# A change to a kernel

A Trainium2 kernel in Tile for eight cores. Each change is traced through the code before it is run; then its result is given, and at the end why.

## The inputs

From the reference program:

~~~python
D_MODEL = 1024
BATCH = 1
SEQ = 1024
DEPTH = 1
N_MIXERS = 2
N_FNET_LAYERS = (DEPTH + N_MIXERS - 1) // N_MIXERS
N_SSD_LAYERS = DEPTH // N_MIXERS
LN_EPS = 1e-5
DEEPNORM_ALPHA = (2.0 * DEPTH) ** 0.25
DEEPNORM_BETA = (8.0 * DEPTH) ** -0.25
FN_WIDTH = D_MODEL
FN_GROUPS = 8
FN_GROUP_DIM = FN_WIDTH // FN_GROUPS
SSM_EXPAND = 2
D_INNER = SSM_EXPAND * D_MODEL
HEAD_DIM = 64
N_SSM_HEADS = D_INNER // HEAD_DIM
SSM_GROUPS = 8
HEADS_PER_GROUP = N_SSM_HEADS // SSM_GROUPS
D_STATE = 128
SSM_CONV = 5
CHUNK = 128
CONV_DIM = D_INNER + 2 * SSM_GROUPS * D_STATE
D_IN_PROJ = D_INNER + CONV_DIM + 2 * N_SSM_HEADS
D_FF = 2816
FF_CONV = 3
kernel_name = "bidir_fnet_ssd_hybrid_deepnorm"
~~~

The reference program's inputs, by name, type and shape, before any split over the cores:

~~~text
x: bfloat16 [1, 1024, 1024]
emb_ln_g: bfloat16 [1024]
emb_ln_b: bfloat16 [1024]
fn_w_in: bfloat16 [1, 1024, 1024]
fn_b_in: bfloat16 [1, 1024]
fn_w_out: bfloat16 [1, 1024, 1024]
fn_b_out: bfloat16 [1, 1024]
ssd_w_in: bfloat16 [0, 1024, 6208]
ssd_conv_w: bfloat16 [0, 5, 4096]
ssd_conv_b: bfloat16 [0, 4096]
ssd_a_log_fwd: bfloat16 [0, 32]
ssd_a_log_bwd: bfloat16 [0, 32]
ssd_dt_bias_fwd: bfloat16 [0, 32]
ssd_dt_bias_bwd: bfloat16 [0, 32]
ssd_d: bfloat16 [0, 32]
ssd_norm_g: bfloat16 [0, 2048]
ssd_w_out: bfloat16 [0, 2048, 1024]
ln_tok_g: bfloat16 [1, 1024]
ln_tok_b: bfloat16 [1, 1024]
ff_w_up: bfloat16 [1, 1024, 5632]
ff_conv_w: bfloat16 [1, 3, 5632]
ff_conv_b: bfloat16 [1, 5632]
ff_w_down: bfloat16 [1, 2816, 1024]
ln_ffn_g: bfloat16 [1, 1024]
ln_ffn_b: bfloat16 [1, 1024]
~~~

## The kernel

This version passes the check below.

~~~python
import math
from contextlib import ExitStack
import numpy as np
import ml_dtypes
import concourse.bass as bass
from concourse import mybir
from concourse.libnrt import PhysicalAddress, get_dma_mask_from_physical, logical_to_physical_core_id
BF = mybir.dt.bfloat16
F32 = mybir.dt.float32
ALU = mybir.AluOpType
ACTF = mybir.ActivationFunctionType
ENG = mybir.EngineType
G = [list(range(8))]
ALPHA = 2.0 ** 0.25
EPS = 1e-5
N = 1024
NS = 129
FS = 352
KP = [128, 128, 96]
KO = [0, 4, 1, 5, 2, 6, 3, 7]
PC = [(0, 1), (1, 2), (2, 4), (4, 6), (6, 8)]
def input_shard_spec():
    return {}
def _tables():
    rows = np.zeros((8, 128), np.int64)
    for t in range(8):
        rows[t, 0:64] = 64 * t + np.arange(64)
        rows[t, 64:128] = 961 - 64 * t + np.arange(64)
    rows[0, 127] = 512
    n = rows.reshape(-1)
    tab = np.zeros((8, N, NS), np.float64)
    rs = np.zeros((8, NS), np.float64)
    for c in range(8):
        k = 64 * c + np.arange(64)
        ph = 2 * np.pi * ((n[:, None] * k[None, :]) % N) / N
        tab[c, :, 0:64] = np.cos(ph)
        tab[c, :, 65:129] = np.sin(ph)
    tab[0, :, 64] = np.where(n % 2 == 0, 1.0, -1.0) - 1.0
    rs[0, 0] = N
    rs[0, 64] = -N
    tab /= 32.0
    rs /= 32.0
    t = tab.reshape(8, 8, 128, NS).transpose(0, 2, 1, 3).reshape(8, 128, 8 * NS)
    r = np.broadcast_to(rs[:, None, :], (8, 128, NS))
    t = np.concatenate([t, r], axis=2).reshape(8 * 128, 9 * NS)
    c = np.arange(128)
    ph = 2 * np.pi * ((c[:, None] * c[None, :]) % 128) / 128
    s = 1 / math.sqrt(128.0)
    ct = np.concatenate([np.cos(ph) * s, np.sin(ph) * s, -np.sin(ph) * s, np.eye(128)], axis=1)
    pm = np.concatenate([0.5 * (c[:, None] % 64 == c[None, :] % 64), 0.25 * (c[:, None] % 32 == c[None, :] % 32)],
                        axis=1).astype(np.float32)
    sel = np.zeros((8, 8, 6 * 128 + NS + 8), np.float64)
    sel[:, 0, 0:128] = 1.0
    sel[:, 1, 128:256] = ALPHA
    sel[:, 3, 128:256] = 1.0
    sel[:, 4, 256:384] = 1.0
    sel[:, 5, 384:512] = ALPHA
    sel[:, 6, 512:640] = 1.0
    sel[:, 7, 640:768] = 1.0
    sel[:, 2, 768:768 + NS] = rs
    sel[:, :, 768 + NS:] = np.eye(8)
    bf = ml_dtypes.bfloat16
    return t.astype(bf), ct.astype(bf), pm, sel.reshape(64, -1).astype(bf)
def kernel(tc, ins, outs):
    nc = tc.nc
    V, S, P, T, SY = nc.vector, nc.scalar, nc.gpsimd, nc.tensor, nc.sync
    x = ins["x"][0]
    w_in = ins["fn_w_in"][0]
    w_out = ins["fn_w_out"][0]
    w_up = ins["ff_w_up"][0]
    w_dn = ins["ff_w_down"][0]
    cw = ins["ff_conv_w"][0]
    cb = ins["ff_conv_b"][0]
    out = outs[0][0]
    t_np, ct_np, pm_np, sel_np = _tables()
    seq_tab = nc.inline_tensor(t_np, name="seq_tab")
    ch_tab = nc.inline_tensor(ct_np, name="ch_tab")
    pm_tab = nc.inline_tensor(pm_np, name="pm_tab")
    sel_tab = nc.inline_tensor(sel_np, name="sel_tab")
    def dep(a, b, why):
        tc.add_manual_dep(a.ins, b.ins.name,
                          mybir.DependencyInfo(mybir.DependencyClass.Sync, mybir.DependencyReason.DATA), reason=why)
    with (
        tc.sbuf_pool(name="sb", bufs=1) as sb,
        tc.sbuf_pool(name="wk", bufs=2) as wk,
        tc.sbuf_pool(name="st", bufs=4) as st,
        tc.manual_schedule(),
        ExitStack() as es,
    ):
        tab = sb.tile([128, 9, NS], BF, name="tab")
        ctab = sb.tile([128, 3, 128], BF, name="ctab")
        idt = sb.tile([128, 128], BF, name="idt")
        pmt = sb.tile([128, 2, 128], F32, name="pmt")
        sel = sb.tile([128, 6 * 128 + NS + 9], BF, name="sel")
        xo = sb.tile([128, 1024], BF, name="xo")
        xt = sb.tile([128, 8, 1024], BF, name="xt")
        tabs = sb.tile([128, 8, NS], BF, name="tabs")
        csb = sb.tile([128, NS], BF, name="csb")
        nones = sb.tile([128, 128], BF, name="nones")
        bfix = sb.tile([128, 8, 2], F32, name="bfix")
        rows8 = sb.tile([128, 1024], BF, name="rows8")
        cwt = sb.tile([4, 2, FS], BF, name="cwt")
        wi = sb.tile([128, 8, 1024], BF, name="wi")
        wo = sb.tile([128, 2, 8, 512], BF, name="wo")
        wu = sb.tile([128, 8, 2, FS], BF, name="wu")
        wd = [xt, sb.tile([128, 8, 1024], BF, name="wd1"), sb.tile([128, 6, 1024], BF, name="wd2")]
        dm = sb.tile([128, 512], BF, name="dm")
        mhalf = sb.tile([128, 1], F32, name="mhalf")
        hown = sb.tile([128, 2, 8, 64], BF, name="hown")
        hA = [sb.tile([128, 8, b - a, 64], BF, name=f"hA{i}") for i, (a, b) in enumerate(PC)]
        hB = [sb.tile([128, 8, 4, 64], BF, name=f"hB{i}") for i in range(2)]
        gsend = [[sb.tile([KP[p], 8, 64], BF, name=f"gs{h}{p}") for p in range(3)] for h in range(2)]
        grecv = [[sb.tile([128, 8, 64], BF, name=f"gr{h}{p}") for p in range(2)] for h in range(2)]
        gr4 = [sb.tile([128, 9, 64], BF, name=f"gr4{h}") for h in range(2)]
        gr5 = [sb.tile([128, 11, 64], BF, name=f"gr5{h}") for h in range(2)]
        yb = [[sb.tile([128, 512], BF, name=f"y{p}{gv}") for gv in range(2)] for p in range(2)]
        y45 = [sb.tile([128, 512], BF, name=f"y{i}") for i in (4, 5)]
        wp = sb.tile([128, 8, 192], BF, name="wp")
        cw45 = sb.tile([128, 2, 4], F32, name="cw45")
        wx5 = sb.tile([128, 1], F32, name="wx5")
        tx5 = sb.tile([128, 1], F32, name="tx5")
        ec = sb.tile([128, 9], F32, name="ec")
        q128 = sb.tile([128, 128], F32, name="q128")
        epst = sb.tile([128, 1], F32, name="epst")
        hl = sb.tile([128, 6], F32, name="hl")
        oA = sb.tile([128, 8, 512], BF, name="oA")
        oB = [sb.tile([128, 8, 256], BF, name=f"oB{i}") for i in range(2)]
        g0bc = sb.tile([128, 1024], BF, name="g0bc")
        g2h = sb.tile([128, 512], BF, name="g2h")
        b2h = sb.tile([128, 512], BF, name="b2h")
        g2q = sb.tile([128, 256], BF, name="g2q")
        b2q = sb.tile([128, 256], BF, name="b2q")
        so = sb.tile([128, 2], F32, name="so")
        stall = sb.tile([128, 8, 2], F32, name="stall")
        V.memset(rows8[:].bitcast(F32), 0.0)
        V.memset(sel[:].bitcast(F32), 0.0)
        V.memset(mhalf[:], -0.5)
        V.memset(ec[:], 0.0)
        V.memset(ec[:, 1::3], EPS / ALPHA ** 2)
        V.memset(epst[:], EPS)
        V.memset(q128[:], 1 / 128)
        def load_pair(m, eng=SY):
            eng.dma_start(out=xt[0:64, 2 * m:2 * m + 2, :],
                          in_=x[128 * m:128 * m + 128, :].rearrange("(a p) d -> p a d", p=64))
            if m == 0:
                eng.dma_start(out=xt[64:128, 1, :], in_=x[897:961, :])
                eng.dma_start(out=xt[64:127, 0, :], in_=x[961:1024, :])
                eng.dma_start(out=xt[127:128, 0, :], in_=x[512:513, :])
            else:
                if m == 3:
                    eng.dma_start(out=idt[:], in_=ch_tab[:, 384:512])
                b = 961 - 64 * (2 * m + 1)
                eng.dma_start(out=xt[64:128, 2 * m:2 * m + 2, :][:, ::-1, :],
                              in_=x[b:b + 128, :].rearrange("(a p) d -> p a d", p=64))
        vecs = ["emb_ln_g", "emb_ln_b", "fn_b_in", "fn_b_out", "ln_tok_g", "ln_tok_b", "ln_ffn_g", "ln_ffn_b"]
        def load_row(i):
            src = ins[vecs[i]][:] if i < 2 else ins[vecs[i]][0]
            P.dma_start(out=rows8[i:i + 1, :], in_=src.rearrange("(a b) -> a b", a=1))
        P.dma_start(out=xt[0:64, 2:4, :], in_=x[128:256, :].rearrange("(a p) d -> p a d", p=64))
        for i in range(8):
            load_row(i)
        P.dma_start(out=xt[64:128, 2:4, :][:, ::-1, :], in_=x[769:897, :].rearrange("(a p) d -> p a d", p=64))
        pid = SY.partition_id()
        pida = S.partition_id()
        SY.dma_start(out=xo[0:64, :], in_=x[bass.ds(pid * 64, 64), :])
        SY.dma_start(out=xo[127:128, :], in_=x[bass.ds(1024 - ((pid + 7) % 8 + 1) * 64, 1), :])
        S.dma_start(out=xo[64:127, :], in_=x[bass.ds(961 - pida * 64, 63), :])
        S.preload_act_table_set("sqrt_and_others")
        load_pair(2)
        S.dma_start(out=tab[:], in_=seq_tab[bass.ds(pida * 128, 128), :].rearrange("p (a b) -> p a b", b=NS))
        S.dma_start(out=sel[0:8, 0:6 * 128 + NS + 8], in_=sel_tab[bass.ds(pida * 8, 8), :])
        S.dma_start(out=cwt[0:3, :, :],
                    in_=cw.rearrange("t (g f) -> t g f", g=2)[:, :, bass.ds(pida * FS, FS)])
        S.dma_start(out=cwt[3:4, :, :],
                    in_=cb.rearrange("(a g f) -> a g f", a=1, g=2)[:, :, bass.ds(pida * FS, FS)])
        for m in (3, 0):
            load_pair(m)
        for k in range(8):
            SY.dma_start(out=wi[:, k, :], in_=w_in[k * 128:(k + 1) * 128, :])
        SY.dma_start(out=ctab[:], in_=ch_tab[:, 0:384].rearrange("p (a b) -> p a b", b=128))
        for q in range(4):
            SY.dma_start(out=wo[:, 0, 2 * q:2 * q + 2, :],
                         in_=w_out[q * 256:(q + 1) * 256, 0:512].rearrange("(k p) f -> p k f", p=128))
        for c in range(2):
            for a, b in ((0, 4), (4, 8)) if c == 0 else ((0, 4), (4, 6), (6, 8)):
                SY.dma_start(out=wo[:, 1, a:b, c * 256:(c + 1) * 256],
                             in_=w_out[a * 128:b * 128, 512 + c * 256:768 + c * 256]
                             .rearrange("(k p) f -> p k f", p=128))
        wup = w_up.rearrange("(k p) (g f) -> p k g f", p=128, g=2)
        for k in range(8):
            SY.dma_start(out=wu[:, k, :, :], in_=wup[:, k, :, bass.ds(pid * FS, FS)])
        g2r, b2r = (ins[n][0:1, :] for n in ("ln_ffn_g", "ln_ffn_b"))
        for m, gd, bd in ((64, g2h, b2h), (32, g2q, b2q)):
            for q in range(128 // m):
                for dst, src in ((gd, g2r), (bd, b2r)):
                    SY.dma_start(out=dst[q * m:q * m + m, :],
                                 in_=src[:, q * 8 * m:(q + 1) * 8 * m].to_broadcast([m, 8 * m]))
        SY.dma_start(out=pmt[:], in_=pm_tab[:, :].rearrange("p (a b) -> p a b", a=2))
        V.memset(csb[:], 0.0)
        V.memset(nones[:], -1.0)
        V.memset(oB[0][:].bitcast(F32), 0.0)
        V.memset(dm[:].bitcast(F32), 0.25)
        ident = idt[:]
        def rstd_of(r, ve):
            P.tensor_tensor(r, ve, mhalf[:], ALU.pow)
        sc = sb.tile([128, 8, 8], F32, name="sc")
        scw = sb.tile([128, 6, 4], F32, name="scw")
        YT = sb.tile([128, 8, NS], BF, name="YT")
        HT = sb.tile([128, 9, NS], BF, name="HT")
        fT = sb.tile([128, 8, 128], BF, name="fT")
        r1 = sb.tile([128, 1024], BF, name="r1")
        xoh = sb.tile([128, 1024], BF, name="xoh")
        xh1 = sb.tile([128, 1024], BF, name="xh1")
        rsf = sb.tile([128, 2], F32, name="rsf")
        so6 = st.tile([128, 2, 6], F32, name="s6")
        for i in range(2):
            V.bn_stats(so6[:, i, :], xo[:, i * 512:(i + 1) * 512])
        mvo = st.tile([128, 2], F32, name="mv")
        V.bn_aggr(mvo[:], so6[:].rearrange("p a b -> p (a b)"))
        veo = st.tile([128, 1], F32, name="ve")
        V.tensor_scalar(veo[:], mvo[:, 1:2], EPS, None, ALU.add)
        sob = so[:].bitcast(BF)
        stb = stall[:].rearrange("p a b -> p (a b)").bitcast(BF).rearrange("p (a b) -> p a b", b=4)
        V.tensor_copy(sob[:, 2:3], mvo[:, 0:1])
        V.tensor_tensor(sob[:, 3:4], mvo[:, 0:1], sob[:, 2:3], ALU.subtract)
        with tc.collective(replica_groups=G, shared_outs=[stall[:]], sems=1) as cc:
            rstd_of(so[:, 0:1], veo[:])
            inc = cc.remote_dma_broadcast_einops(stall[:], so[:], remote_sem=cc.sems[0], repeat="R p f -> S p R f")
            cc.wait_inc(cc.sems[0], inc, acquire=[stall[:]])
        shared = [t[:] for t in hA + hB + grecv[0] + grecv[1] + gr4 + gr5 + [oA] + oB]
        cc = es.enter_context(tc.collective(replica_groups=G, shared_outs=shared, sems=22))
        with tc.psum_pool(name="pa", bufs=1) as pa:
            def bank(tag, dt=F32):
                return pa.tile([128, 512 if dt is F32 else 1024], dt, name="b" + tag, tag=tag)
            def warm(dst, n, rhs=None):
                for _ in range(n):
                    T.matmul(dst, dm[:, 0:128], dm[:] if rhs is None else rhs, start=True, stop=True,
                             skip_group_check=True)
            zw = bank("Z0")
            def yslot(t, j):
                return t[j // 3][:, (j % 3) * NS:(j % 3 + 1) * NS]
            def bview(t, n=3):
                return t[:, 0:n * NS].rearrange("p (a c) -> p a c", c=NS)
            def bcast(tag, l, h):
                z = bank(tag)
                T.matmul(z[:], l, rows8[:, h * 512:(h + 1) * 512], start=True, stop=True)
                return z
            warm(zw[:], 9)
            ps1 = bank("H0")
            for k in range(8):
                T.matmul(ps1[:, k * 2:k * 2 + 2], rows8[:, k * 128:(k + 1) * 128], sel[:, 768 + NS:770 + NS],
                         start=True, stop=True, skip_group_check=True)
            z0 = [bcast(t, sel[:, 0:128], h) for h, t in enumerate(("H1", "H2"))]
            z = [bank("Z0"), bank("Z1")]
            T.matmul(z[0][:], sel[:, 128:256], rows8[:, 0:512], start=True, stop=False)
            T.matmul(z[1][:, 0:256], sel[:, 128:256], rows8[:, 512:768], start=True, stop=False)
            Yp = [bank(f"Y{i}") for i in range(3)]
            cps = bank("H0")
            order = [4, 5, 2, 3, 6, 7, 0, 1]
            for i, s in enumerate(order):
                if i in (2, 5):
                    S.activation(tabs[:, s, :], tab[:, s, :], ACTF.Copy, scale=stall[:, s, 0:1])
                else:
                    V.tensor_scalar(tabs[:, s, :], tab[:, s, :], stall[:, s, 0:1], None, ALU.mult)
            V.tensor_scalar(xoh[:], xo[:], mvo[:, 0:1], so[:, 0:1], ALU.subtract, ALU.mult)
            V.tensor_copy(rsf[:], tab[:, 8, 0:65:64])
            V.tensor_copy(sc[:, :, 0:2], ps1[:, 0:16].rearrange("p (a b) -> p a b", b=2))
            for h in range(2):
                S.copy(g0bc[:, h * 512:(h + 1) * 512], z0[h][:])
                V.scalar_tensor_tensor(r1[:, h * 512:(h + 1) * 512], xoh[:, h * 512:(h + 1) * 512], ALPHA,
                                       g0bc[:, h * 512:(h + 1) * 512], ALU.mult, ALU.mult)
            for i, s in enumerate(order):
                for d in range(8):
                    T.matmul(yslot(Yp, d), xt[:, s, d * 128:(d + 1) * 128], tabs[:, s, :],
                             start=(i == 0 and d % 3 == 0), stop=(i == 7), skip_group_check=True)
                if i == 3:
                    for j, q in enumerate(order):
                        T.matmul(cps[0:2, 0:NS], stb[:, q, 2:4], tabs[:, q, :], start=(j == 0), stop=(j == 7))
                    V.tensor_copy(csb[0:2, :], cps[0:2, 0:NS])
                    V.tensor_tensor(csb[32:34, :], cps[0:2, 0:NS], csb[0:2, :], ALU.subtract)
                if i == 6:
                    for d in range(8):
                        T.matmul(yslot(Yp, d), nones[:], csb[:], start=False, stop=False, skip_group_check=True)
            Hp = [bank(f"H{j}") for j in range(3)]
            for c in range(8):
                T.matmul(yslot(Hp, c)[:, 0:65:64], rows8[:, c * 128:(c + 1) * 128], sel[:, 768:833:64],
                         start=(c % 3 == 0), stop=False, skip_group_check=True)
            for j in range(2):
                V.tensor_scalar(bfix[:, :, j], sc[:, :, 1], rsf[:, j:j + 1], None, ALU.mult)
            def yevac(a, b):
                V.tensor_tensor(YT[:, a:b, :], Yp[a // 3][:, a % 3 * NS:(a % 3 + b - a) * NS]
                                .rearrange("p (a c) -> p a c", c=NS),
                                sc[:, a:b, 0:1].to_broadcast([128, b - a, NS]), ALU.mult)
            def yfix(sl):
                V.tensor_tensor(YT[:, sl, 0:65:64], YT[:, sl, 0:65:64], bfix[:, sl, :], ALU.add)
            for d in (3, 4, 5):
                S.activation(YT[:, d, :], yslot(Yp, d), ACTF.Copy, scale=sc[:, d, 0:1])
            yevac(0, 1)
            yfix(slice(0, 1))
            yevac(1, 3)
            yfix(slice(1, 3))
            yfix(slice(3, 6))
            yevac(6, 8)
            yfix(slice(6, 8))
            for zz, cs in ((z[0][:], slice(0, 512)), (z[1][:, 0:256], slice(512, 768))):
                T.matmul(zz, ident, r1[:, cs], start=False, stop=False)
            for k, c in [(k, c) for k in range(6) for c in range(8)] + \
                    [(k, c) for cs in ((0, 1, 2), (3, 4, 5), (6, 7)) for k in range(6, 8) for c in cs]:
                T.matmul(yslot(Hp, c), wi[:, k, c * 128:(c + 1) * 128], YT[:, k, :],
                         start=False, stop=(k == 7), skip_group_check=True)
            S.copy(HT[:, 0:3, :], bview(Hp[0]))
            V.memset(oB[1][:].bitcast(F32), 0.0)
            V.tensor_copy(HT[:, 3:6, :], bview(Hp[1]))
            S.copy(HT[:, 6:8, :], bview(Hp[2], 2))
            fa, fb, fc = (bank(f"Y{i}") for i in range(3))
            f1 = [fa[:, 0:384].rearrange("p (a b) -> p a b", b=64), fc[:, 0:128].rearrange("p (a b) -> p a b", b=64)]
            f2 = [fb[:, 0:384].rearrange("p (a b) -> p a b", b=64),
                  fc[:, 128:256].rearrange("p (a b) -> p a b", b=64)]
            for i, (a, b) in enumerate(((0, 3), (3, 6), (6, 8))):
                o1 = f1[0][:, a:b, :] if i < 2 else f1[1]
                o2 = f2[0][:, a:b, :] if i < 2 else f2[1]
                st1 = i != 1
                T.matmul(o1, ctab[:, 0, :], HT[:, a:b, 0:64], start=st1, stop=False, skip_group_check=True)
                T.matmul(o1, ctab[:, 2, :], HT[:, a:b, 65:129], start=False, stop=True, skip_group_check=True)
                T.matmul(o2, ctab[:, 0, :], HT[:, a:b, 0:64], start=(i == 0), stop=False, skip_group_check=True)
                T.matmul(o2[:, :, 0], ctab[:, 0, :], HT[:, a:b, 64], start=False, stop=False, skip_group_check=True)
                T.matmul(o2, ctab[:, 1, :], HT[:, a:b, 65:129], start=False, stop=True, skip_group_check=True)
            z.append(bank("H0"))
            T.matmul(z[2][:, 0:256], sel[:, 128:256], rows8[:, 768:1024], start=True, stop=False)
            zc = [(z[0][:], slice(0, 512)), (z[1][:, 0:256], slice(512, 768)), (z[2][:, 0:256], slice(768, 1024))]
            T.matmul(zc[2][0], ident, r1[:, zc[2][1]], start=False, stop=False)
            V.tensor_copy(fT[:, 0:6, 0:64], f1[0])
            S.copy(fT[:, 0:6, 64:128], f2[0][:, :, ::-1])
            V.tensor_copy(fT[:, 6:8, 0:64], f1[1])
            V.tensor_copy(fT[:, 6:8, 64:128], f2[1][:, :, ::-1])
            V.memset(oA[:].bitcast(F32), 0.0)
            s6 = st.tile([128, 3, 6], F32, name="s6z")
            for h, (zz, cs) in enumerate(zc):
                for g in range(8):
                    T.matmul(zz, fT[:, g, :], wo[:, int(h > 0), g, slice(cs.start % 512, (cs.stop - 1) % 512 + 1)],
                             start=False, stop=(g == 7))
                V.bn_stats(s6[:, h, :], zz)
            ps2 = bank("Y1", BF)
            for k in range(8):
                T.transpose(ps2[:, k * 8:k * 8 + 8], rows8[0:8, k * 128:(k + 1) * 128], ident[0:8, 0:8])
            ps3 = ps2[:, 64:128]
            for gv in range(2):
                for p in range(2):
                    j = gv * 2 + p
                    T.transpose(ps3[:, j * 4:j * 4 + 4], cwt[0:4, gv, p * 128:p * 128 + 128], ident[0:4, 0:4])
                o = 64 * (1 - gv)
                T.transpose(ps3[o:o + 64, 16:20], cwt[0:4, gv, 256:320], ident[0:4, 0:4])
            for q in range(4):
                T.transpose(ps3[q * 32:q * 32 + 32, 20:24], cwt[0:4, 1 - q % 2, 320:352], ident[0:4, 0:4])
            warm(bank("Y0")[:], 4)
            mv = st.tile([128, 2], F32, name="mv")
            V.bn_aggr(mv[:], s6[:].rearrange("p a b -> p (a b)"))
            sd = st.tile([128, 1], F32, name="sd")
            S.activation(sd[:], mv[:, 1:2], ACTF.Sqrt, bias=epst[:])
            rs_ = st.tile([128, 1], F32, name="rstd")
            V.reciprocal(rs_[:], sd[:])
            V.tensor_copy(sc[:, :, 4:6], ps2[:, 0:64].rearrange("p (a b) -> p a b", b=8)[:, :, 4:6])
            nm = st.tile([128, 1], F32, name="nm")
            V.scalar_tensor_tensor(nm[:], mv[:, 0:1], -1.0, rs_[:], ALU.mult, ALU.mult)
            def xh(eng, zi, a, b):
                zz, cs = zc[zi][0], slice(zc[zi][1].start + a, zc[zi][1].start + b)
                if eng is S:
                    S.activation(xh1[:, cs], zz[:, a:b], ACTF.Identity, scale=rs_[:], bias=nm[:])
                else:
                    V.tensor_scalar(xh1[:, cs], zz[:, a:b], mv[:, 0:1], rs_[:], ALU.subtract, ALU.mult)
            def turn(eng, s, tag):
                tpt = bank(tag, BF)
                k = KO[s]
                T.transpose(tpt[:, 0:128], xh1[:, k * 128:(k + 1) * 128], ident)
                o = hown[:, :, s, :]
                i_ = tpt[:, 0:128].rearrange("p (a b) -> p a b", b=64)
                if eng is S:
                    S.activation(o, i_, ACTF.Identity, scale=sc[:, k, 4:5], bias=sc[:, k, 5:6])
                else:
                    V.tensor_scalar(o, i_, sc[:, k, 4:5], sc[:, k, 5:6], ALU.mult, ALU.add)
            xh(V, 0, 0, 128)
            xh(S, 1, 0, 128)
            xh(V, 0, 128, 256)
            xh(S, 1, 128, 256)
            turn(V, 0, "H1")
            turn(S, 1, "H2")
            turn(V, 2, "Y2")
            turn(V, 3, "Y0")
            xh(V, 0, 256, 512)
            xh(S, 2, 0, 256)
            turn(V, 4, "Z1")
            turn(S, 5, "H1")
            turn(V, 6, "H2")
            turn(S, 7, "Z0")
            S.preload_act_table_set("silu_and_others")
            V.tensor_copy(scw[:, 0:2].rearrange("p a b -> p (a b)"), ps3[:, 0:8])
            V.tensor_scalar(scw[:, 2:4].rearrange("p a b -> p (a b)"), ps3[:, 8:16], 1 / ALPHA, None, ALU.mult)
            V.tensor_copy(cw45[:].rearrange("p a b -> p (a b)"), ps3[:, 16:24])
            V.tensor_scalar(cw45[0:64, 0, :], cw45[0:64, 0, :], 1 / ALPHA, None, ALU.mult)
            for o in (0, 64):
                V.tensor_scalar(cw45[o:o + 32, 1, :], cw45[o:o + 32, 1, :], 1 / ALPHA, None, ALU.mult)
            V.tensor_copy(wx5[0:64], cw45[0:64, 1, 0:1])
            V.tensor_copy(wx5[64:128], cw45[64:128, 1, 2:3])
            for g in range(2):
                V.tensor_copy(wp[:, :, 64 * g:64 * g + 64], wu[:, :, 1 - g, 256:320])
            for g in range(2):
                V.tensor_copy(wp[:, :, 128 + 32 * g:160 + 32 * g], wu[:, :, 1 - g, 320:352])
        with (
            tc.psum_pool(name="pd", bufs=1, reuse_waits="tile") as pd,
            tc.psum_pool(name="pu", bufs=2, reuse_waits="tile") as pu,
        ):
            loc = cc.sems[21]
            ag = []
            for i, (a, b) in enumerate(PC):
                inc = cc.remote_dma_broadcast_einops(hA[i][:], hown[:, 0, a:b, :], remote_sem=cc.sems[i],
                                                     repeat="R p a f -> S p R a f", local_sem=loc)
                ag.append(cc.last_trigger)
                cc.wait_inc(cc.sems[i], inc, acquire=[hA[i][:]])
            for i in range(2):
                inc = cc.remote_dma_broadcast_einops(hB[i][:], hown[:, 1, 4 * i:4 * i + 4, :],
                                                     remote_sem=cc.sems[5 + i], repeat="R p a f -> S p R a f",
                                                     local_sem=loc)
                ag.append(cc.last_trigger)
                cc.wait_inc(cc.sems[5 + i], inc, acquire=[hB[i][:]])
            wdl = []
            wdr = w_dn.rearrange("(r f) d -> f r d", f=FS)
            parts = [(wd[p][:, r, :], w_dn[r * FS + p * 128:r * FS + p * 128 + 128, :])
                     for p in range(2) for r in range(8)]
            parts += [(wd[2][64 * q:64 * q + 64, j:j + 2, :], wdr[256:320, 2 * j + q:2 * j + q + 3:2, :])
                      for j in (0, 2) for q in range(2)]
            parts += [(wd[2][32 * q:32 * q + 32, 4:6, :], wdr[320:352, q:q + 5:4, :]) for q in range(4)]
            for dst, src in parts:
                    d_ = SY.dma_start(out=dst, in_=src)
                    if len(wdl) < 4:
                        dep(d_, ag[6], "weights behind the gather")
                    else:
                        dep(d_, wdl[-4], "short queue, so that the exchanges do not wait")
                    wdl.append(d_)
            acc = [pd.tile([128, 512], F32, name=f"acc{h}") for h in range(3)]
            pstat = pd.tile([128, 512], F32, name="pstat")
            ups = {}
            def rhs_of(h, k):
                s = KO.index(k)
                if h:
                    return hB[s // 4][:, ::-1, s % 4, :]
                i = [i for i, (a, b) in enumerate(PC) if a <= s < b][0]
                return hA[i][:, :, s - PC[i][0], :]
            def up_main(h, p, gvs=(0, 1)):
                if gvs[0] == 0:
                    ups[h, p] = [pu.tile([128, 512], F32, name=f"up{gv}") for gv in range(2)]
                ks = [(k, gv) for k in KO for gv in gvs]
                if h + p:
                    ks = [(k, gv) for gv in gvs for k in range(8)]
                for j, (k, gv) in enumerate(ks):
                    if h + p == 0 and j == 4:
                        down_init(range(2, 4))
                    T.matmul(ups[h, p][gv][:], wu[:, k, gv, p * 128:p * 128 + 128], rhs_of(h, k),
                             start=(k == 0), stop=(k == 7))
            def up4(h):
                ups[h, 4] = pu.tile([128, 512], F32, name="up0")
                for k in range(8):
                    T.matmul(ups[h, 4][:], wp[:, k, 0:128], rhs_of(h, k), start=(k == 0), stop=(k == 7))
            def up5():
                ups[5] = pu.tile([128, 512], F32, name="up1")
                for k in range(8):
                    for h in range(2):
                        o = 64 * (1 - h)
                        T.matmul(ups[5][o:o + 64, :], wp[:, k, 128:192], rhs_of(h, k), start=(k == 0), stop=(k == 7),
                                 skip_group_check=True)
            def halo():
                for c in range(5):
                    for k in range(8):
                        w = wu[:, k, c % 2, c // 2 * 128:c // 2 * 128 + 128] if c < 4 else wp[:, k, 0:128]
                        T.matmul(pstat[:, 8 + c:9 + c], w, hB[KO.index(k) // 4][:, 0, KO.index(k) % 4, 63:64],
                                 start=False, stop=(k == 7), skip_group_check=True)
            def tap(o, i_, w):
                V.scalar_tensor_tensor(o, i_, w, o, ALU.mult, ALU.add)
            def add(o, i_):
                V.tensor_tensor(o, o, i_, ALU.add)
            def act_taps(h, y, u, w, tag):
                S.activation(y[:], u[:], ACTF.Identity, scale=w[:, 1:2], bias=w[:, 3:4])
                t = wk.tile([128, 512], BF, name="tr" + tag)
                S.activation(t[:, 0:511 - h], u[:, 1:512 - h], ACTF.Copy, scale=w[:, 2:3])
                return t
            def evac(h, p):
                return [act_taps(h, yb[p][gv], ups[h, p][gv], scw[:, gv * 2 + p, :], str(gv)) for gv in range(2)]
            def side_taps(h, y, u, w, c, t):
                w0, w2 = w[:, 0:1], w[:, 2:3]
                e = 512 - h
                tap(y[:, 1:e], u[:, 0:e - 1], w0)
                if h == 0:
                    V.tensor_copy(hl[:, c:c + 1], u[:, 511:512])
                    tap(y[:, 511:512], pstat[:, 8 + c:9 + c], w2)
                else:
                    tap(y[:, 511:512], hl[:, c:c + 1], w0)
                    tap(y[:, 0:1], u[:, 511:512], w0)
                    tap(y[:, 511:512], u[:, 0:1], w2)
                add(y[:, 0:e - 1], t[:, 0:e - 1])
            def product(h, gs, sg, y):
                o = gs if h == 0 else gs[:, ::-1, :]
                V.tensor_tensor(o, sg.rearrange("p (a b) -> p a b", b=64), y.rearrange("p (a b) -> p a b", b=64),
                                ALU.mult)
            def a2a(h, p):
                sem = cc.sems[7 + h * 3 + p]
                gs = gsend[h][p]
                if p < 2:
                    moves = [(grecv[h][p][:], gs[:])]
                else:
                    moves = [(gr4[h][64 * q:64 * q + 64, 1 - q:9 - q, :], gs[0:64]) for q in range(2)]
                    moves += [(gr5[h][32 * q:32 * q + 32, 3 - q:11 - q, :], gs[64:96]) for q in range(4)]
                inc = 0
                for dst, src in moves:
                    inc += cc.remote_dma_broadcast_einops(dst, src, remote_sem=sem,
                                                          rearrange="R p S f -> S p R f", local_sem=loc)
                cc.wait_inc(sem, inc, acquire=[d for d, _ in moves])
            def glu(h, p, t):
                sg = wk.tile([128, 512], BF, name="sg")
                for gv in range(2):
                    side_taps(h, yb[p][gv], ups[h, p][gv], scw[:, gv * 2 + p, :], p * 2 + gv, t[gv])
                    if gv == 0:
                        S.activation(sg[:], yb[p][0][:], ACTF.Silu)
                product(h, gsend[h][p][:], sg[:], yb[p][1][:])
                a2a(h, p)
            def evac4(h):
                return act_taps(h, y45[0], ups[h, 4], cw45[:, 0, :], "0")
            def glu4(h, t, between=None):
                y = y45[0]
                side_taps(h, y, ups[h, 4], cw45[:, 0, :], 4, t)
                sg = wk.tile([128, 512], BF, name="sg")
                S.activation(sg[0:64, :], y[64:128, :], ACTF.Silu)
                r = between() if between else None
                product(h, gsend[h][2][0:64], sg[0:64, :], y[0:64, :])
                return r
            def evac5():
                return act_taps(1, y45[1], ups[5], cw45[:, 1, :], "1")
            def glu5(t):
                y, u, w = y45[1], ups[5], cw45[:, 1, :]
                lo, hi = slice(0, 64), slice(64, 128)
                V.tensor_copy(tx5[lo], u[hi, 511:512])
                V.tensor_copy(tx5[hi], u[lo, 511:512])
                tap(y[:, 1:511], u[:, 0:510], w[:, 0:1])
                tap(y[:, 511:512], tx5[:], wx5[:])
                tap(y[lo, 0:1], u[lo, 511:512], w[lo, 0:1])
                tap(y[hi, 510:511], u[hi, 511:512], w[hi, 2:3])
                tap(y[lo, 511:512], u[lo, 0:1], w[lo, 2:3])
                tap(y[hi, 511:512], u[hi, 510:511], w[hi, 0:1])
                add(y[:, 0:510], t[:, 0:510])
                sg = wk.tile([128, 512], BF, name="sg")
                S.activation(sg[64:96, :], y[96:128, :], ACTF.Silu)
                S.activation(sg[0:32, :], y[32:64, :], ACTF.Silu)
                product(0, gsend[0][2][64:96], sg[64:96, :], y[64:96, :])
                product(1, gsend[1][2][64:96], sg[0:32, :], y[0:32, :])
            G2, B2, OO = [g2h, g2q, g2q], [b2h, b2q, b2q], [oA] + oB
            BT = [(0, 0, 64), (1, 32, 32), (1, 0, 32)]
            def down_init(pairs):
                for j in pairs:
                    for b, (h, o, m) in enumerate(BT):
                        n = m // 16
                        for s in (2 * j, 2 * j + 1):
                            q, kk = divmod(KO[s], n)
                            T.matmul(acc[b][q * m:q * m + m, kk * 128:(kk + 1) * 128], hown[:, h, s, o:o + m], ident,
                                     start=(kk == 0), stop=False, skip_group_check=True)
            def down(b, p, rs=None):
                h, o, m = BT[b]
                w = 8 * m
                for r in rs or range(8 if p < 2 else 6):
                    g = grecv[h][p][:, r] if p < 2 else gr4[h][:, 2 * r + 1] if r < 4 else gr5[h][:, 4 * r - 13]
                    for q in range(128 // m):
                        T.matmul(acc[b][q * m:q * m + m, 0:w], g[:, o:o + m], wd[p][:, r, q * w:(q + 1) * w],
                                 start=False, stop=(p == 2 and r == 5), skip_group_check=True)
            def stats(b):
                w = 8 * BT[b][2]
                s6 = st.tile([128, 6], F32, name="s6f")
                V.bn_stats(s6[:], acc[b][:, 0:w])
                mv_ = st.tile([128, 3], F32, name="mvf")
                V.bn_aggr(mv_[:, 0:2], s6[:])
                V.tensor_scalar(mv_[:, 2:3], mv_[:, 0:1], -1.0, None, ALU.mult)
                V.scalar_tensor_tensor(mv_[:, 1:2], mv_[:, 0:1], mv_[:, 0:1], mv_[:, 1:2], ALU.mult, ALU.add)
                return mv_
            def pair(b, mv_):
                T.matmul(pstat[:, 16 + 3 * b:19 + 3 * b], pmt[:, int(b > 0), :], mv_[:], start=False, stop=True,
                         skip_group_check=True)
            def centre(b):
                w = 8 * BT[b][2]
                ms = st.tile([128, 3], F32, name="ms")
                V.tensor_copy(ms[:], pstat[:, 16 + 3 * b:19 + 3 * b])
                m, e2, nm_ = (ms[:, i:i + 1] for i in range(3))
                sd = st.tile([128, 1], F32, name="sd")
                S.activation(sd[:], m, ACTF.Sqrt, bias=e2, scale=nm_)
                rs_ = st.tile([128, 1], F32, name="rstd")
                o = wk.tile([128, 512], F32, name="o")
                V.scalar_tensor_tensor(o[:, 0:w], acc[b][:, 0:w], m, G2[b][:], ALU.subtract, ALU.mult)
                V.reciprocal(rs_[:], sd[:])
                return o, rs_
            def finish(b, o, rs_, c=None):
                w = 8 * BT[b][2]
                cs = slice(0, w) if c is None else slice(c * w // 2, (c + 1) * w // 2)
                V.scalar_tensor_tensor(OO[b][:, 0, cs], o[:, cs], rs_[:], B2[b][:, cs], ALU.mult, ALU.add)
            def send(b):
                oo = OO[b]
                np_ = 4 if b == 2 else 2
                pw = 128 // np_
                for arm in tc.SwitchCoreId([ENG.Pool], n=128):
                    r = arm.logical % 8
                    dst = logical_to_physical_core_id(arm.logical - r, arm.node_id_4)
                    if r:
                        pa_ = PhysicalAddress.from_phys(dst)
                        for i in range(np_):
                            ps = slice(i * pw, i * pw + pw)
                            cc.remote_dma(oo[ps, r, :], oo[ps, 0, :], remote_sem=cc.sems[13 + 2 * b + i],
                                          pid=pa_.pnc, routing_id=pa_.rid,
                                          dma_engine_mask=get_dma_mask_from_physical(int(arm) % 128, dst))
            def gather(b):
                oo = OO[b]
                np_ = 4 if b == 2 else 2
                pw = 128 // np_
                for arm in tc.SwitchCoreId([ENG.Pool, ENG.SP, ENG.Activation], n=128):
                    if arm.logical % 8 == 0:
                        dst = logical_to_physical_core_id(arm.logical, arm.node_id_4)
                        n = sum(bin(get_dma_mask_from_physical(
                            logical_to_physical_core_id(arm.logical + q, arm.node_id_4), dst)).count("1")
                            for q in range(1, 8))
                        cc.wait_entry_barrier(synchronizes=[oo[:]])
                        for i in range(np_):
                            cc.wait_inc(cc.sems[13 + 2 * b + i], n, acquire=[oo[i * pw:i * pw + pw, :, :]])
                        store(b)
                        if b == 2:
                            store_rows()
            def store(b):
                eng = [SY, S]
                if b == 0:
                    for q in range(2):
                        eng[q].dma_start(out=out[0:512, q * 512:q * 512 + 512].rearrange("(r p) f -> p r f", p=64),
                                         in_=oA[q * 64:q * 64 + 64, :, :])
                    return
                n = 32 if b == 2 else 31
                for q in range(4):
                    cs = slice(q * 256, q * 256 + 256)
                    dv = out[512:1024, cs].rearrange("(r p) f -> p r f", p=64)[:, ::-1, :]
                    o0 = 33 if b == 1 else 1
                    eng[q % 2].dma_start(out=dv[o0:o0 + n], in_=oB[b - 1][q * 32:q * 32 + n, :, :])
            def store_rows():
                ov = oB[0][31::32, :, :]
                P.dma_start(out=out[512:513, :].rearrange("r (q f) -> q r f", q=4), in_=ov[:, 0:1, :])
                P.dma_start(out=out[576::64, :].rearrange("r (q f) -> q r f", q=4)[:, ::-1, :], in_=ov[:, 1:8, :])
            T.matmul(pstat[:, 16:25], q128[:], ec[:], start=True, stop=False, skip_group_check=True)
            down_init(range(2))
            up_main(0, 0)
            t00 = evac(0, 0)
            up_main(0, 1, (0,))
            halo()
            up_main(0, 1, (1,))
            glu(0, 0, t00)
            t01 = evac(0, 1)
            up4(0)
            glu(0, 1, t01)
            t04 = evac4(0)
            up5()
            glu4(0, t04)
            t5 = evac5()
            down(0, 0)
            up_main(1, 0)
            glu5(t5)
            a2a(0, 2)
            t10 = evac(1, 0)
            up_main(1, 1)
            glu(1, 0, t10)
            t11 = evac(1, 1)
            up4(1)
            glu(1, 1, t11)
            t14 = evac4(1)
            down(0, 1)
            down(0, 2)
            glu4(1, t14)
            S.preload_act_table_set("sqrt_and_others")
            a2a(1, 2)
            m0 = stats(0)
            down(1, 0)
            down(1, 1, range(4))
            pair(0, m0)
            down(1, 1, range(4, 8))
            finish(0, *centre(0))
            send(0)
            down(1, 2)
            m1 = stats(1)
            down(2, 0)
            down(2, 1, range(5))
            pair(1, m1)
            down(2, 1, range(5, 8))
            finish(1, *centre(1))
            send(1)
            gather(0)
            down(2, 2)
            m2_ = stats(2)
            pair(2, m2_)
            finish(2, *centre(2))
            send(2)
            gather(1)
            gather(2)
            cc.wait_inc(loc, 23 * nc.gpsimd.remote_dma_broadcast_local_sem_inc,
                        acquire_for_writing=[hown[:]] + [g[:] for g in gsend[0] + gsend[1]], block_collective=True)
~~~

## The check

Each version is built for the chip and then run in the instruction-level simulator with its race detector on. The run must end, and the outputs must be finite and agree with the reference within bounds. A version can fail by a data race, a semaphore race, a deadlock, NaN or inf, wrong values, a read of memory that it has not written, or a refusal by the build. The simulator fills memory that was never written with NaN and refuses most reads of bytes that still belong to an earlier tile. Tile gives a tile its slot at its first write; tiles of one tag take their slots in the order in which the code first writes them, while other ready work may be reordered; a deadlock over slots is found when the kernel is built.

## Change 1, to the kernel above

~~~diff
--- before.py
+++ after.py
@@ -187,15 +187,8 @@
                              in_=w_out[a * 128:b * 128, 512 + c * 256:768 + c * 256]
                              .rearrange("(k p) f -> p k f", p=128))
         wup = w_up.rearrange("(k p) (g f) -> p k g f", p=128, g=2)
-        for k in range(8):
+        for k in KO[:6]:
             SY.dma_start(out=wu[:, k, :, :], in_=wup[:, k, :, bass.ds(pid * FS, FS)])
-        g2r, b2r = (ins[n][0:1, :] for n in ("ln_ffn_g", "ln_ffn_b"))
-        for m, gd, bd in ((64, g2h, b2h), (32, g2q, b2q)):
-            for q in range(128 // m):
-                for dst, src in ((gd, g2r), (bd, b2r)):
-                    SY.dma_start(out=dst[q * m:q * m + m, :],
-                                 in_=src[:, q * 8 * m:(q + 1) * 8 * m].to_broadcast([m, 8 * m]))
-        SY.dma_start(out=pmt[:], in_=pm_tab[:, :].rearrange("p (a b) -> p a b", a=2))
         V.memset(csb[:], 0.0)
         V.memset(nones[:], -1.0)
         V.memset(oB[0][:].bitcast(F32), 0.0)
@@ -236,6 +229,8 @@
                 for _ in range(n):
                     T.matmul(dst, dm[:, 0:128], dm[:] if rhs is None else rhs, start=True, stop=True,
                              skip_group_check=True)
+            for tag in ("Y1", "Z1", "H1", "H2", "Y2", "Z0", "Y0", "H0"):
+                bank(tag)
             zw = bank("Z0")
             def yslot(t, j):
                 return t[j // 3][:, (j % 3) * NS:(j % 3 + 1) * NS]
@@ -358,7 +353,10 @@
             sd = st.tile([128, 1], F32, name="sd")
             S.activation(sd[:], mv[:, 1:2], ACTF.Sqrt, bias=epst[:])
             rs_ = st.tile([128, 1], F32, name="rstd")
+            V.tensor_copy(scw[:, 0:2].rearrange("p a b -> p (a b)"), ps3[:, 0:8])
+            V.tensor_scalar(scw[:, 2:4].rearrange("p a b -> p (a b)"), ps3[:, 8:16], 1 / ALPHA, None, ALU.mult)
             V.reciprocal(rs_[:], sd[:])
+            V.tensor_copy(cw45[:].rearrange("p a b -> p (a b)"), ps3[:, 16:24])
             V.tensor_copy(sc[:, :, 4:6], ps2[:, 0:64].rearrange("p (a b) -> p a b", b=8)[:, :, 4:6])
             nm = st.tile([128, 1], F32, name="nm")
             V.scalar_tensor_tensor(nm[:], mv[:, 0:1], -1.0, rs_[:], ALU.mult, ALU.mult)
@@ -368,12 +366,12 @@
                     S.activation(xh1[:, cs], zz[:, a:b], ACTF.Identity, scale=rs_[:], bias=nm[:])
                 else:
                     V.tensor_scalar(xh1[:, cs], zz[:, a:b], mv[:, 0:1], rs_[:], ALU.subtract, ALU.mult)
-            def turn(eng, s, tag):
-                tpt = bank(tag, BF)
+            def turn(eng, s, tpt, c=0):
                 k = KO[s]
-                T.transpose(tpt[:, 0:128], xh1[:, k * 128:(k + 1) * 128], ident)
+                t = tpt[:, c * 128:c * 128 + 128]
+                T.transpose(t, xh1[:, k * 128:(k + 1) * 128], ident)
                 o = hown[:, :, s, :]
-                i_ = tpt[:, 0:128].rearrange("p (a b) -> p a b", b=64)
+                i_ = t.rearrange("p (a b) -> p a b", b=64)
                 if eng is S:
                     S.activation(o, i_, ACTF.Identity, scale=sc[:, k, 4:5], bias=sc[:, k, 5:6])
                 else:
@@ -382,20 +380,19 @@
             xh(S, 1, 0, 128)
             xh(V, 0, 128, 256)
             xh(S, 1, 128, 256)
-            turn(V, 0, "H1")
-            turn(S, 1, "H2")
-            turn(V, 2, "Y2")
-            turn(V, 3, "Y0")
+            turn(V, 0, bank("H1", BF))
+            turn(S, 1, bank("H2", BF))
+            turn(V, 2, bank("Y2", BF))
+            turn(V, 3, bank("Y0", BF))
+            warm(bank("Y1")[:], 2)
             xh(V, 0, 256, 512)
             xh(S, 2, 0, 256)
-            turn(V, 4, "Z1")
-            turn(S, 5, "H1")
-            turn(V, 6, "H2")
-            turn(S, 7, "Z0")
+            tv, ts = bank("Z0", BF), bank("H0", BF)
+            turn(S, 5, ts)
+            turn(V, 4, tv)
+            turn(S, 7, ts, 1)
+            turn(V, 6, tv, 1)
             S.preload_act_table_set("silu_and_others")
-            V.tensor_copy(scw[:, 0:2].rearrange("p a b -> p (a b)"), ps3[:, 0:8])
-            V.tensor_scalar(scw[:, 2:4].rearrange("p a b -> p (a b)"), ps3[:, 8:16], 1 / ALPHA, None, ALU.mult)
-            V.tensor_copy(cw45[:].rearrange("p a b -> p (a b)"), ps3[:, 16:24])
             V.tensor_scalar(cw45[0:64, 0, :], cw45[0:64, 0, :], 1 / ALPHA, None, ALU.mult)
             for o in (0, 64):
                 V.tensor_scalar(cw45[o:o + 32, 1, :], cw45[o:o + 32, 1, :], 1 / ALPHA, None, ALU.mult)
@@ -422,6 +419,18 @@
                                                      local_sem=loc)
                 ag.append(cc.last_trigger)
                 cc.wait_inc(cc.sems[5 + i], inc, acquire=[hB[i][:]])
+            lates = []
+            for k in KO[6:]:
+                lates.append(SY.dma_start(out=wu[:, k, :, :], in_=wup[:, k, :, bass.ds(pid * FS, FS)]))
+            g2r, b2r = (ins[n][0:1, :] for n in ("ln_ffn_g", "ln_ffn_b"))
+            for m, gd, bd in ((64, g2h, b2h), (32, g2q, b2q)):
+                for q in range(128 // m):
+                    for dst, src in ((gd, g2r), (bd, b2r)):
+                        lates.append(SY.dma_start(out=dst[q * m:q * m + m, :],
+                                                  in_=src[:, q * 8 * m:(q + 1) * 8 * m].to_broadcast([m, 8 * m])))
+            lates.append(SY.dma_start(out=pmt[:], in_=pm_tab[:, :].rearrange("p (a b) -> p a b", a=2)))
+            dep(lates[0], ag[1], "behind the first pieces")
+            dep(lates[2], ag[4], "behind the gather")
             wdl = []
             wdr = w_dn.rearrange("(r f) d -> f r d", f=FS)
             parts = [(wd[p][:, r, :], w_dn[r * FS + p * 128:r * FS + p * 128 + 128, :])
@@ -453,6 +462,8 @@
                     ks = [(k, gv) for gv in gvs for k in range(8)]
                 for j, (k, gv) in enumerate(ks):
                     if h + p == 0 and j == 4:
+                        down_init(range(2))
+                    if h + p == 0 and j == 8:
                         down_init(range(2, 4))
                     T.matmul(ups[h, p][gv][:], wu[:, k, gv, p * 128:p * 128 + 128], rhs_of(h, k),
                              start=(k == 0), stop=(k == 7))
@@ -644,7 +655,6 @@
                 P.dma_start(out=out[512:513, :].rearrange("r (q f) -> q r f", q=4), in_=ov[:, 0:1, :])
                 P.dma_start(out=out[576::64, :].rearrange("r (q f) -> q r f", q=4)[:, ::-1, :], in_=ov[:, 1:8, :])
             T.matmul(pstat[:, 16:25], q128[:], ec[:], start=True, stop=False, skip_group_check=True)
-            down_init(range(2))
             up_main(0, 0)
             t00 = evac(0, 0)
             up_main(0, 1, (0,))
~~~

### Trace

1. The hunks, in order.
 - Early loads: the `wu` loop shrinks from `range(8)` to `KO[:6]`. The loads of `g2h`, `b2h`, `g2q`, `b2q` and `pmt` leave this place.
 - PSUM pool `pa`: eight `bank(tag)` calls are added before `zw`, with tags Y1, Z1, H1, H2, Y2, Z0, Y0, H0.
 - Vector queue: the two `scw` ops and the `cw45` copy, all reading `ps3` (bank Y1), move up around `V.reciprocal(rs_...)`.
 - `turn` takes a tile and a column block `c` in place of a tag.
 - Calls: turns 0 to 3 keep H1, H2, Y2, Y0. A `warm` of two matmuls on Y1 is added. Turns 5 and 7 share `ts` (H0), turns 4 and 6 share `tv` (Z0). The old `scw`/`cw45` lines go.
 - After the gathers: `lates` loads `wu` for `KO[6:]`, then the gain and bias tiles, then `pmt`, with two manual dependencies.
 - `up_main`: `down_init(range(2))` now comes at `j == 4`, and `down_init(range(2, 4))` at `j == 8`.
 - The `down_init(range(2))` before `up_main(0, 0)` is removed.

2. Early loads. `KO = [0, 4, 1, 5, 2, 6, 3, 7]`, so `KO[:6]` covers k = 0, 4, 1, 5, 2, 6 and `KO[6:]` covers k = 3, 7. Together these are all eight, each once. Does any reader of `wu[:, 3]` or `wu[:, 7]` stand before the late loads? The readers are `up_main`, `halo` and the `wp` copies. Step 7 takes them.

3. The added `bank(tag)` calls write nothing. Could an unwritten tile hold the only slot of its tag, so that `zw = bank("Z0")` never gets one? A slot is given at the first write, and these eight have no write, so they occupy nothing. The calls fix the order in which the tags are named. What the builder makes of that order is not in the printed lines, and no fault follows from it.

4. The moved Vector ops. `ps3 = ps2[:, 64:128]` is filled by the transposes of `cwt` before `bn_aggr`. Columns 0 to 15 come from four transposes of 4 columns, and 16 to 23 from the `16:20` and `20:24` writes over both halves or four quadrants. Everything read is written. The later in-place scalings of `cw45` still follow its copy. `sc[:, :, 4:6]` is still copied before any `turn` uses it. The new `warm(bank("Y1")[:], 2)` takes the Y1 slot after `ps2`. All readers of `ps2` now stand before it in the code, namely the two `scw` ops, the `cw45` copy and the `sc` copy, so its release can be met. Had `scw` stayed below, the tile would still have had readers after its successor's first write; the move removes that.

5. Shared banks in `turn`. `tv` takes Z0 and `ts` takes H0.
 - Z0 held `z[0]`, last read by `xh(V, 0, 256, 512)`. H0 held `z[2]`, last read by `xh(S, 2, 0, 256)`. Both reads precede the new tiles' first writes.
 - Trip one: `turn(S, 5, ts)` transposes into `ts[:, 0:128]` and ScalarE reads it. Then `turn(V, 4, tv)` does the same through VectorE.
 - Trip three: `turn(S, 7, ts, 1)` writes `ts[:, 128:256]` in the same bank that ScalarE may be reading for slot 5. Is that a bank conflict? The Trainium skill's page on PSUM says that two engines in one bank and quadrant collide even at disjoint columns. Tile tracks same-bank overlap within a tensor and serialises the two engines, so the transpose waits for the read.
 - The flags: the same page says that a 2-byte transpose clears the bank's bits but overwrites and never accumulates. Nothing accumulates in `ts` or `tv`, and the first block has been read. The blocks are 128 elements at byte offsets 0 and 256, so the pairs are aligned.

6. `down_init` at `j == 4` and `j == 8`. For `h + p == 0`, `ks` has 16 entries (k = 0, 0, 4, 4, 1, 1, ...), so both points occur once. Pairs 0 and 1 cover s = 0..3 (k = 0, 4, 1, 5); pairs 2 and 3 cover k = 2, 6, 3, 7. In `acc[0]`, n = 4: k = 0 and k = 4 carry `start` for the two halves, before the other columns. In `acc[1]` and `acc[2]`, n = 2: k = 0, 4, 2, 6 start quadrants 0, 2, 1, 3, each ahead of k = 1, 5, 3, 7. Every `start` still comes first in its region, and `down` comes much later. The `ups` banks are separate tiles. This closes.

7. The readers of `wu`.
 - `up_main(0, 0)` follows the late loads in code order, so its matmuls for k = 3 and 7 wait on them. `halo` follows too.
 - The end of the `pa` block, which lies between the `cw45` hunk and the gather hunk and is not edited, has `V.tensor_copy(wp[:, :, 64 * g:64 * g + 64], wu[:, :, 1 - g, 256:320])` and `V.tensor_copy(wp[:, :, 128 + 32 * g:160 + 32 * g], wu[:, :, 1 - g, 320:352])`. The second axis is the full `:`, hence k = 0..7.
 - Do these copies get the late data? The late loads `SY.dma_start(out=wu[:, k, :, :], ...)` are written after the `pa` block and after the seven gathers. Dependencies follow code order: for the copies, the only earlier writers are the six loads of `KO[:6]`. The late DMA is a later writer of bytes that the copies read, so it is made to wait for the copies, not the reverse.
 - Does anything else write `wu[:, 3]` or `wu[:, 7]` earlier? No memset and no other load names `wu`; it is a `bufs=1` tile with its own name. The hunk counts confirm that the copies stand: the offset goes from minus 3 after the `cw45` hunk to minus 3 at old line 422, so no line was removed between.
 - With g = 0, the first `wp` copy reads `wu[:, 3, 1, 256:320]` and `wu[:, 7, 1, 256:320]`, 64 bf16 elements per partition each, never written. The other three copies read the like.

8. Consequence. The bytes carry the simulator's fill of NaN. They go to `wp[:, 3, :]` and `wp[:, 7, :]`, which feed `halo` for c = 4, `up4` and `up5`. The copies need no wait that could come from the late loads, so they run on every schedule.

9. The remaining dependencies. `lates[0]` waits for `ag[1]` and `lates[2]` for `ag[4]`; `ag` holds seven triggers, indices 0 to 6, and the first weight load waits for `ag[6]`. The order 1, 4, 6 along the SP queue is ascending. The triggers need `hown`, which depends on no late load. Could TensorE block a trigger? The `turn` work precedes `up_main` on TensorE, so no cycle forms. `g2h`, `b2h`, `g2q`, `b2q` and `pmt` are first read in `pair` and `centre`, far below the new loads.

10. Weighing. The PSUM reshuffle, the moved `down_init` and the manual dependencies close. The fault is the unmoved set of `wp` copies, which read two of the eight `wu` slices ahead of their only writers. It is certain and is met before the FFN starts. NaN in the output is its later effect; the first event is the read of unwritten SBUF. The forecast is a failure by a read of never-written memory.

Verdict before the run: it reads memory that it has not written, or goes out of bounds (chance of passing: 3 in 100).

### Result

The version read memory that it had not written, or went out of bounds.

~~~text
concourse.bass_interp.WorkerFailure: Worker process crashed during simulation: 1 (exit code 1), 2 (exit code 1), 3 (exit code 1), 4 (exit code 1), 5 (exit code 1), 6 (exit code 1), 7 (exit code 1), 8 (exit code 1)
Worker 1 raised RuntimeError: Attempt to read data for sbuf tensor wu_120 (id: 21) accessed memory that's partially uninitialized
(The other workers' errors are in this exception's `raised`, and on stderr.)
~~~

## Trying a fix

Steps 7 and 8 found it: `wu_120` in the message is `wu`, partly unwritten at k = 3 and 7 when the `wp` copies read it. The repair puts those copies after the late loads in the code and before `halo`.

~~~diff
--- before.py
+++ after.py
@@ -399,8 +399,4 @@
             V.tensor_copy(wx5[0:64], cw45[0:64, 1, 0:1])
             V.tensor_copy(wx5[64:128], cw45[64:128, 1, 2:3])
-            for g in range(2):
-                V.tensor_copy(wp[:, :, 64 * g:64 * g + 64], wu[:, :, 1 - g, 256:320])
-            for g in range(2):
-                V.tensor_copy(wp[:, :, 128 + 32 * g:160 + 32 * g], wu[:, :, 1 - g, 320:352])
         with (
             tc.psum_pool(name="pd", bufs=1, reuse_waits="tile") as pd,
@@ -432,4 +428,8 @@
             dep(lates[0], ag[1], "behind the first pieces")
             dep(lates[2], ag[4], "behind the gather")
+            for g in range(2):
+                V.tensor_copy(wp[:, :, 64 * g:64 * g + 64], wu[:, :, 1 - g, 256:320])
+            for g in range(2):
+                V.tensor_copy(wp[:, :, 128 + 32 * g:160 + 32 * g], wu[:, :, 1 - g, 320:352])
             wdl = []
             wdr = w_dn.rearrange("(r f) d -> f r d", f=FS)
~~~

All eight `wu` slices now have a writer before the copies, so Tile makes VectorE wait for both late loads. The new risk is a cycle: those loads wait for `ag[1]`, whose source `hown` comes from turns earlier in every queue, so none forms. `halo`, `up4` and `up5` still follow the copies. No tile or semaphore is added. What remains is a second fault hidden by the first, perhaps in the shared `ts` and `tv` banks. Chance of passing: 88 in 100.

The patched version passed the check.

The pass confirms that the `wp` copies were the fault; it does not prove alone the hunks for PSUM, `down_init` or the dependencies, and the patched version was not run on a chip. The patch cures. It gives up copying the six early slices before the gathers. The forecast's "earlier in every queue" is wrong: the turns use only the TensorE, VectorE and ScalarE queues.

## Why change 1 failed

Dependencies follow code order: a read waits for the writers above it, and a writer below it waits for the read. The message and the pass of the patched version bear this out. In the passing kernel `for k in range(8)` wrote every slice above the same copies. A chip would be harmed too (not run): `wp[:, 3]` and `wp[:, 7]` would hold whatever SBUF held, and feed `up4`, `up5` and `halo` with c = 4.

The trace in hindsight. The forecast was right, and step 7 decided it. Recounting `KO`, the 16 entries of `ks`, the hunk offset of minus 3 and the seven triggers gives the same numbers. One clause of step 9 is false: `b2h` and `b2q` are first read in `finish`, through `B2[b][:, cs]`, not in `pair` or `centre`; `finish` too is far below the new loads, so the verdict does not change. Step 3 left open what the builder makes of the order of the tags, which is not printed; the patched version keeps those `bank` calls and passes. That pass also shows, for the simulator only and for all hunks together, that the shared H0 and Z0 tiles, the moved `down_init` and the manual dependencies pass the check.

To carry over. When part of a tile's load is moved later in the code, look for every reader that stands between the old and new places, whole-axis slices included: Tile orders such a reader before the moved load, not after it.
